# A change to a kernel

A Trainium2 kernel in raw Bass. Each change is traced through the code before it is run; then its result is given, and at the end why.

## The inputs

From the reference program:

~~~python
D_MODEL = 1024
BATCH = 1
SEQ = 512
DEPTH = 1
GRID_W = 64
CTX_LEN = 256
MIX_WIDTH = D_MODEL
POOL_WIDTH = MIX_WIDTH // 2
N_POOL_GROUPS = 4
POOL_GROUP_DIM = POOL_WIDTH // N_POOL_GROUPS
POOL_WINDOWS = (2, 4, 8, 16)
ATTN_WIDTH = MIX_WIDTH - POOL_WIDTH
N_HEADS = 8
HEAD_DIM = ATTN_WIDTH // N_HEADS
NA_KH = 8
NA_KW = 16
NA_QB = 16
NA_KB = 32
NA_NCB = GRID_W // NA_QB
D_FF = 4 * D_MODEL
N_MOD = 6
EPS = 1e-6
N_MEM = 256
MLA_HEADS = 4
QK_NOPE = 128
QK_ROPE = 64
QK_HEAD = QK_NOPE + QK_ROPE
V_HEAD = 128
Q_LORA = 384
KV_LORA = 256
ROPE_THETA = 10000.0
Q_BLOCK = 128
HG_HEADS = 4
HG_DK = 128
HG_DV = 128
HG_CHUNK = 64
MEM_HEADS = 4
MEM_HEAD_DIM = 128
MLA_WIDTH = MLA_HEADS * V_HEAD
HG_KWIDTH = HG_HEADS * HG_DK
HG_WIDTH = HG_HEADS * HG_DV
MEM_WIDTH = MEM_HEADS * MEM_HEAD_DIM
MIX_WIDTH_2 = MLA_WIDTH + HG_WIDTH + MEM_WIDTH
D_FF_2 = -(-8 * D_MODEL // (3 * 256)) * 256
IN_WIDTH = Q_LORA + KV_LORA + QK_ROPE + 2 * HG_KWIDTH + 2 * HG_WIDTH + MEM_WIDTH
def setup_inputs(seed=0):
    out = dict(first_inputs(seed))
    for name, value in second_inputs(seed + 1).items():
        if name != "x":
            out[name + "_2"] = value
    return out
def setup_inputs(seed=0):
    import zlib
    import numpy as np
    out = dict(_drawn_inputs(seed))
    spreads = {}
    factors = {'rpb': 8.0,
     'q_a_norm_2': 3.98,
     'mla_q_norm_2': 4.108,
     'mla_k_norm_2': 4.073,
     'hg_lb_logits_2': 8.0,
     'hg_out_norm_2': 4.307,
     'mem_q_norm_2': 3.57,
     'mla_out_norm_2': 3.622,
     'mem_out_norm_2': 3.83,
     'norm_ffn_2': 2.766}
    for name, (base, spread) in spreads.items():
        noise = np.random.default_rng([zlib.crc32(name.encode()), seed]).standard_normal(out[name].shape)
        drawn = base * np.exp(spread * noise) if base else spread * noise
        out[name] = __import__('jax').numpy.asarray(drawn.astype(out[name].dtype))
    for name, factor in factors.items():
        out[name] = (out[name] * factor).astype(out[name].dtype)
    return out
~~~

## The kernel

This version passes the check below. Parts that the changes do not touch are left out, as marked.

~~~python
import itertools
from collections import namedtuple
import numpy as np
import concourse.bass as bass
from concourse import mybir
F32 = mybir.dt.float32
F32R = mybir.dt.float32r
U8 = mybir.dt.uint8
I32 = mybir.dt.int32
ALU = mybir.AluOpType
ACT = mybir.ActivationFunctionType
AX = mybir.AxisListType.X
EPS = 1e-6
NEG = -1e30
NRAW = 4
NHL = 3
CB = 8
# ... lines 18 to 20 left out
    at = 0
# ... lines 22 to 30 left out
O_ID, O_PERM, O_NA, O_CAUSAL, O_INVF, NCST = 0, 128, 256, 1024, 1152, 1153
WIDE = {"w_in": (12, 16), "w_mem_kv_2": (4, 8), "w_in_2": (14, 18), "w_ukv_2": (4, 8)}
HALF = {"w_mlp_out": 16, "w_down_2": 11, "w_out_2": 4}
def plan_weights():
# ... lines 35 to 37 left out
    def wide(name, m0, ks):
        plan.extend((name, k, m0 + j, False) for k in ks for j in range(4))
# ... lines 40 to 61 left out
        tile("w_out", m, range(8))
# ... lines 63 to 68 left out
            tile("w_mlp_in", 16 * half + m, range(8))
# ... lines 70 to 79 left out
    for m in (4, 5, 0, 1, 2, 3):
        tile("w_uq_2", m, range(3))
# ... lines 82 to 90 stand in the diff
            group([("w_gate_2", 0), ("w_up_2", 0), ("w_gate_2", 1), ("w_up_2", 1)], range(8))
        for m in range(2 if half == 0 else 0, 11):
            tile("w_gate_2", 11 * half + m, range(8))
# ... lines 94 to 102 left out
def _wide(name, m):
    lo, hi = WIDE.get(name, (0, 0))
# ... lines 105 to 107 left out
    for at, b in enumerate(PLAN):
# ... lines 109 to 114 left out
    for at, b in enumerate(PLAN):
# ... lines 116 to 123 left out
PLACE, SPLIT, COUNT, RAISED, ROWS = _tables()
SPLIT_AT = list(SPLIT)
def done(name, k, m):
    return COUNT[PLACE[name, k, m]]
def chunk_done(i):
# ... lines 129 to 137 stand in the diff
    def wait_ge(self, sem, value):
        if value > self.met.get(sem.name, 0):
            self.engine.wait_ge(sem, value)
            self.met[sem.name] = value
SIGNALS = (
# ... lines 143 to 150 left out
    "scores biased top expd recip scaled turned turned_sb weighed attended "
    "mix y y_sq m_sq k_mem v_mem post xt_sum "
    "mk_sq mk_n relu relu_sq y_half y_full lb_v lb_a "
    "post2 add2_v add2_g f_raw sig gate kk q_raw q_silu qk masks angle trig vt_a vt_v "
# ... lines 155 to 161 stand in the diff
    n = [0, *itertools.accumulate(stages.values())]
    return namedtuple("Before", stages)(*n[:-1])
SQ = before(x=8, c=8, xt=8, f=8, h3=8, lat=5, om=4, x2=12)
ADD_V = before(c=7, m=7, h3=7)
ADD_G = before(x=7, y=7, f=7, lat=3, om=3, x2=10)
HI = before(h1=8, hc=8, mix=8, hm=8, h2=8, b=32, h3=8, lat=5, ml=4, h4=8, fb=22)
# ... lines 168 to 170 left out
LO = before(b=32, h3=8, lat=5, ml=4, h4=8, fb=22)
# ... lines 172 to 185 left out
def _steps():
# ... lines 187 to 189 left out
    for i in range(19):
        dense = i in (0, 1, 2, 4, 5, 6, 8, 9, 12, 13, 18)
        steps.append(Step(False, d if dense else None, None, i))
# ... lines 193 to 198 stand in the diff
    def turn(*tiles):
        nonlocal n
        for t in tiles:
            of[t] = n % 7
# ... lines 203 to 209 left out
    for half in range(2):
        turn(*(("w_mlp_in", 16 * half + m) for m in range(16)))
        turn(*(("w_mlp_out", 8 * half + m) for m in range(8)))
    turn(*(("w_in_2", m) for m in (10, 11, 12, 13, 6, 7, 8, 9)), *(("vt", i) for i in range(4)))
# ... lines 214 to 222 stand in the diff
        for m in range(11):
            turn(("w_gate_2", 11 * half + m), ("w_up_2", 11 * half + m))
        turn(*(("w_down_2", 8 * half + m) for m in range(8)))
    return of
BANK = _banks()
def build(nc, xt, xn, ctxt, memt, pos, wall, vec, cst, invc, hmask, rpbw, poolw, out):
# ... lines 229 to 232 left out
    K = 1024
    base = 16512
    def at(name, offset, shape, dt=F32):
        return nc.alloc_sbuf_tensor_at(name, shape, dt, offset=base + offset)
    xT = at("xT", 0, [128, 8, 512])
# ... lines 238 to 242 left out
    tm = [at("tmp", (88 + 2 * i) * K, [128, 512]) for i in range(4)]
    rs = [at("rs", (96 + 2 * i) * K, [128, 512]) for i in range(2)]
    acc = [at("acc", (100 + 2 * i) * K, [128, 512]) for i in range(2)]
    t0 = 104 * K
    cs = at("cst", t0, [128, NCST])
# ... lines 248 to 252 left out
    eps = at("eps", t0 + 6432, [128, 1])
# ... lines 254 to 259 stand in the diff
    xc = vE[:, :, :].rearrange("p a (b t) -> p (a b) t", t=256)
    qT = at("qT", R + 24 * K, [128, 4, 512])
    kT = at("kT", R + 32 * K, [128, 4, 512])
# ... lines 263 to 276 left out
    kvM = at("kvM", R, [128, 4, 512])
# ... lines 278 to 280 left out
    xm = at("xm", R + 24 * K, [128, 8, 256])
    hmH = at("hmH", R + 32 * K, [128, 8, 256], F32R)
    hmL = at("hmL", R + 40 * K, [128, 8, 256], F32R)
# ... lines 284 to 291 stand in the diff
    lf = at("lf", Z + 16 * K, [128, 4, 512])
    vt = at("vt", Z + 24 * K, [128, 4, 512])
    hm = at("hm", Z + 32 * K, [128, 8, 128], U8)
    qM = at("qM", Z + 33 * K, [128, 4, 512])
    PX = [at("PX", Z + (41 + 4 * i) * K, [128, 2, 512]) for i in range(2)]
    AA = [at("AA", Z + (49 + 2 * i) * K, [128, 512]) for i in range(2)]
    EE = [[at("EE", Z + (53 + 4 * w + 2 * i) * K, [128, 512]) for i in range(2)] for w in range(2)]
# ... lines 299 to 312 stand in the diff
    vl = at("vl", Z + 24 * K, [128, 4, 512])
# ... lines 314 to 322 stand in the diff
    bl = [hL[:, j, :] for j in range(8)] + [mlL[:, j, :] for j in range(3)]
    bank = [nc.alloc_psum_tensor(f"bank{i}", [128, 512], F32)[:, :] for i in range(8)]
    STAT = bank[7]
    def vc(name, j=0):
        p = VEC[name][0] + j
        return vecs[:, p:p + 1]
# ... lines 329 to 347 left out
    NA = namedtuple("NA", "n base w sc pt o P PT scale")
    near = NA(32, 0, lambda i: 512, lambda i: 4 + i % 3, lambda i: 2 + i % 2, lambda i: i // 8 % 2, P1, PT1, 1.0)
    memory = NA(16, MEM0, lambda i: 256, lambda i: i % 2, lambda i: 2, lambda i: 3, P2, PT2, 128.0 ** -0.5)
    latent = NA(16, LAT0, lambda i: 128 * (i % 4 + 1), lambda i: (0, 1, 6)[i % 3], lambda i: 2, lambda i: 3, P3, PT3, 192.0 ** -0.5)
    def tensor_program():
        pe = Queue(nc.tensor)
        matmul, transpose = nc.tensor.matmul, nc.tensor.transpose
        freed = [None] * 8
# ... lines 356 to 359 left out
        def weights(name, k, m, width=1):
# ... lines 361 to 363 left out
            lo, hi = p % CB * 128, (p % CB + width) * 128
# ... lines 365 to 369 left out
        def tile(name, m, ks, outs, part=None):
# ... lines 371 to 380 left out
        def group(tiles, ks, x, outs, beside=None):
# ... lines 382 to 391 left out
        def rows(name, m0, ks, tokens, outs, beside=None):
# ... lines 393 to 404 left out
        def statistic(name, parts, n=512):
            o = claim(7)
            for i, (sq, lo, hi) in enumerate(parts):
                mm = matmul(o[:, 0:n], ones[lo:hi, :], sq, start=i == 0, stop=i == len(parts) - 1)
            mm.then_inc(s.summed, 1)
            freed[7] = s.root, logged(name)
# ... lines 411 to 539 left out
            tile("w_out", m, range(8), [(claim(BANK["w_out", m]), MX)])
# ... lines 541 to 560 left out
        freed[7] = s.root, logged("pre_mlp")
# ... lines 562 to 573 left out
                tile("w_mlp_in", m, range(8), [(claim(BANK["w_mlp_in", m]), X2)])
# ... lines 575 to 679 left out
        def query_head(h):
            lo = 64 * (h % 2)
            pe.wait_ge(s.qn_sq, h + 1)
            pe.wait_ge(s.qp_sq, h // 2 + 1)
            statistic(f"q{h}", [(tm[2 + h % 2][:, :], 0, 128), (qsq[lo:lo + 64, h // 2, :], lo, lo + 64)])
        def key_head(h):
            pe.wait_ge(s.kn_sq, h + 1)
            pe.wait_ge(s.k_sq, 1)
            statistic(f"k{h}", [(tm[2 + h % 2][:, :], 0, 128), (krs[0:64, :], 0, 64)])
        def value_rows(n):
            outs = [claim(BANK["vl", 2 * n + i]) for i in range(2)]
            for k in range(2):
                w_h, w_l, raise_ = weights("w_ukv_2", k, 4, 4)
                x_h, x_l, sem, value = CK(k)
                pe.wait_ge(sem, value)
                for i, o in enumerate(outs):
                    t = slice(256 * n + 128 * i, 256 * n + 128 * i + 128)
                    mm = products(o, x_h[:, t], x_l[:, t], w_h, w_l, k == 0, k == 1)
            if n == 0:
                mm.then_inc(s.vl_mm, 1)
            else:
                mm.then_inc(s.product, 1)
            for i in range(2):
                freed[BANK["vl", 2 * n + i]] = (s.vl_a if i else s.vl_v), n + 1
# ... lines 704 to 708 left out
        def dense(d):
# ... lines 710 to 739 left out
            elif d < 34:
                h = d - 30
                tile("w_uq_2", h, range(3), [(claim(BANK["w_uq_2", h]), CQ)])
# ... lines 743 to 765 stand in the diff
                b = BANK["part", i]
# ... lines 767 to 772 stand in the diff
                pe.wait_ge(s.mq_n, h + 1)
# ... lines 774 to 786 left out
        def latent_item(i):
            if i < latent.n:
                h, nb = divmod(i, 4)
                lo, n = 64 * (h % 2), 128 * (nb + 1)
# ... lines 791 to 796 left out
            if 0 <= i - 3 < latent.n:
# ... lines 798 to 801 left out
                pe.wait_ge(s.vl_v, 2)
# ... lines 803 to 809 stand in the diff
                next(r0)
                next(r1)
            if step.piece is not None:
# ... lines 813 to 825 stand in the diff
            ms = [11 * half + m for m in range(11)]
            if half == 0:
                tiles = [("w_gate_2", 0), ("w_up_2", 0), ("w_gate_2", 1), ("w_up_2", 1)]
                group(tiles, range(8), X4, [claim(BANK[t]) for t in tiles])
                pe.wait_ge(s.add_g, ADD_G.x2 + 10)
# ... lines 831 to 835 left out
                tile("w_gate_2", m, range(8), [(claim(BANK["w_gate_2", m]), X4)])
# ... lines 837 to 841 left out
            for m in range(8):
                b = BANK["w_down_2", 8 * half + m]
                tile("w_down_2", m, range(11 * half, 11 * half + 11), [(claim(b), XB)])
                freed[b] = s.x_out, 8 * half + m + 1
    def scalar_program():
        act = Queue(nc.scalar)
# ... lines 848 to 856 stand in the diff
                act.wait_ge(raw_in[c % NRAW], 16 * (c // NRAW + 1))
                if i >= NHL:
                    act.wait_ge(s.product, chunk_done(i - NHL))
                activation(wH[i % NHL][:, 0:n], raw[c % NRAW][:, 0:n], ACT.Copy).then_inc(s.w_hi, 1)
                split_n += 1
# ... lines 862 to 864 left out
        def copy(dst, src, sem, scale=None):
            if scale is None:
                activation(dst, src, ACT.Copy).then_inc(sem, 1)
            else:
                activation(dst, src, ACT.Copy, scale=scale).then_inc(sem, 1)
# ... lines 870 to 877 left out
        def square(dst, src, sem):
            activation(dst, src, ACT.Square).then_inc(sem, 1)
# ... lines 880 to 956 left out
        def near_out(i):
# ... lines 958 to 962 left out
            activation(tm[0][:, :].rearrange("p (r c) -> p c r", c=64),
                       bank[near.o(i)].rearrange("p (c r) -> p c r", r=8), ACT.Copy).then_inc(s.attended, 1)
            act.wait_ge(s.attended, n + 1)
            copy(hH[:, 4 + n, :], tm[0][:, :], s.hi)
        act.wait_ge(s.rest_g, REST.hc + 4)
        for i in range(near.n + 3):
# ... lines 969 to 974 left out
            if i % 4 == 1 and i < 16:
# ... lines 976 to 981 stand in the diff
            b = bank[BANK["w_out", m]]
            copy(y[:, m, :], b, s.y)
# ... lines 984 to 1038 left out
        def hidden(m):
            act.wait_ge(s.product, done("w_mlp_in", 7, m))
            act.wait_ge(s.lo, LO.b + max(0, m - 2))
# ... lines 1042 to 1046 left out
            activation(t, bank[BANK["w_mlp_in", m]], ACT.Relu).then_inc(s.relu, 1)
            act.wait_ge(s.relu_sq, m + 1)
            if m == 16:
                act.wait_ge(s.product, done("w_mlp_out", 15, 7))
# ... lines 1051 to 1058 stand in the diff
                activation(lb[:, 2, :], lb[:, 2, :], ACT.Exp).then_inc(s.lb_a, 1)
            for m in range(8):
# ... lines 1061 to 1109 left out
        for h in range(4):
# ... lines 1111 to 1117 left out
            activation(kq[:, h, 1, :], kq[:, h, 1, :], ACT.Silu).then_inc(s.q_silu, 1)
        for k in range(8):
            ahead("w_in_2", k, 14)
# ... lines 1121 to 1129 stand in the diff
        ring = turns()
        def recurrence(which):
            ee, px = EE[which], PX[which]
            for n, h in enumerate((which, which + 2)):
                mm0, px0, v0, ex0, a0, g0 = 11 * n, 7 * n, 5 * n, 9 * n, 3 * n, 10 * n
                act.wait_ge(s.gate, 3 * h + 3)
# ... lines 1136 to 1203 left out
        def dense(d):
            if d < 28:
                ahead("w_in_2", 4 * (d % 2) + 3, BESIDE[d // 2])
            elif d < 30:
                ahead("w_uq_2", 2, 4 + d - 28)
            elif d < 34:
# ... lines 1210 to 1219 stand in the diff
                m = d // 2 - 1
# ... lines 1221 to 1226 left out
            if d == 20:
                act.wait_ge(s.kg, 1)
# ... lines 1229 to 1252 left out
            if 34 <= d < 38:
# ... lines 1254 to 1260 stand in the diff
                else:
                    act.wait_ge(s.product, done("w_ukv_2", 1, 7))
                i = 1 if d == 39 else 3
                copy(vl[:, i, :], bank[BANK["vl", i]], s.vl_a, col[:, i:i + 1])
            if d == 46:
                act.wait_ge(s.add_g, ADD_G.om + 3)
# ... lines 1267 to 1271 left out
        def memory_out(i):
# ... lines 1273 to 1277 left out
            act.wait_ge(s.attended, 4 + h + 1)
# ... lines 1279 to 1281 left out
            else:
                if h == 1:
                    act.wait_ge(s.summed, summed("hg2"))
                else:
                    act.wait_ge(s.add_g, ADD_G.om + h - 1)
                square(tm[0][:, :], oM[:, h, :], s.sq)
        def latent_out(i):
# ... lines 1289 to 1307 stand in the diff
                exponent(a, i)
# ... lines 1309 to 1313 left out
        for step in STEPS:
# ... lines 1315 to 1317 left out
            if step.piece is not None:
                dense(step.piece)
            if step.memory is not None:
                attend(memory, step.memory, memory_out)
# ... lines 1322 to 1332 stand in the diff
            copy(gH[:, m, :], xT[:, m, :], s.hi, vc("norm_ffn_2", m))
# ... lines 1334 to 1341 left out
        def gate(m):
            act.wait_ge(s.ga, m + 1)
            activation(tm[m % 4][:, :], tm[m % 4][:, :], ACT.Silu).then_inc(s.silu_g, 1)
        def joined(m):
            act.wait_ge(s.gu, m + 1)
            if m == 0:
                act.wait_ge(s.product, done("w_out_2", 3, 7))
            if m == 11:
                act.wait_ge(s.product, done("w_down_2", 10, 7))
            copy(bh[m % 11], tm[m % 4][:, :], s.hi)
        for half in range(2):
# ... lines 1353 to 1358 stand in the diff
                gate(m)
# ... lines 1360 to 1365 left out
    def vector_program():
        dve = Queue(nc.vector)
        tt, ts, stt = nc.vector.tensor_tensor, nc.vector.tensor_scalar, nc.vector.scalar_tensor_tensor
        late_n = 0
        def rest(low, src, high, sem):
            tt(low, src, high.bitcast(F32), ALU.subtract).then_inc(sem, 1)
# ... lines 1372 to 1446 left out
        def window(g):
            w = (2, 4, 8, 16)[g]
            n = POOL_STEPS[g - 1] if g else 0
            src, length, step, i = up[:, g, :], 528, 1, 0
            dve.wait_ge(s.u, g + 1)
            dve.wait_ge(s.pad, 2)
            while step < w:
# ... lines 1454 to 1456 left out
                src, length, step, i, n = pa[i % 2], length - step, 2 * step, i + 1, n + 1
            lo = w // 2
# ... lines 1459 to 1514 left out
        stt(out=coef[:, 3, :], in0=mod[:, 32:40, 0], scalar=1.0, in1=vcs("g_pre_mlp"), op0=ALU.add,
            op1=ALU.mult).then_inc(s.coef_b, 1)
# ... lines 1517 to 1544 left out
        for j in range(9):
            if j < 8:
                if j >= 2:
                    dve.wait_ge(s.rest_g if j % 2 else s.rest_v, REST.h2 + j // 2)
                tt(tm[j % 2][:, :], xT[:, j, :], rs[0][:, :], ALU.mult).then_inc(s.mult, 1)
            if j:
                i = j - 1
                t = tm[i % 2][:, :]
                dve.wait_ge(s.hi, HI.h2 + i + 1)
                dve.wait_ge(s.mult, MULT.h2 + i + 1)
                ts(t, t, coef[:, 3, i:i + 1], mod[:, 24 + i, 0:1], ALU.mult, ALU.add).then_inc(s.full, 1)
# ... lines 1556 to 1561 stand in the diff
                dve.wait_ge(s.relu, m + 1)
                tt(t, t, t, ALU.mult).then_inc(s.relu_sq, 1)
# ... lines 1564 to 1569 stand in the diff
                dve.wait_ge(s.lb_v, 1)
                tt(lb[:, 1, :], l0, lb[:, 0, :], ALU.subtract).then_inc(s.lb_v, 1)
                tt(lb[:, 2, :], l1, lb[:, 0, :], ALU.subtract).then_inc(s.lb_v, 1)
                dve.wait_ge(s.lb_a, 2)
                tt(lb[:, 0, :], lb[:, 1, :], lb[:, 2, :], ALU.add).then_inc(s.lb_v, 1)
# ... lines 1575 to 1579 left out
                ts(lb[:, 2, :], lb[:, 3, :], -1.0, 1.0, ALU.mult, ALU.add).then_inc(s.lb_v, 1)
# ... lines 1581 to 1618 left out
        for h in range(4):
            dve.wait_ge(s.sig, h + 1)
            dve.wait_ge(s.lb_v, 7)
            ts(lf[:, h, :], lf[:, h, :], lb[:, 2, h:h + 1], lb[:, 3, h:h + 1], ALU.mult, ALU.add).then_inc(s.gate, 1)
            dve.wait_ge(s.gate, 3 * h + 1)
            ts(kq[:, h, 0, :], lf[:, h, :], -1.0, 1.0, ALU.mult, ALU.add).then_inc(s.gate, 1)
            ts(lf[:, h, :], lf[:, h, :], 2.0 ** -63, None, ALU.max).then_inc(s.gate, 1)
        for h in range(4):
            dve.wait_ge(s.product, done("w_in_2", 7, 6 + h))
            tt(kq[:, h, 1, :], bank[BANK["w_in_2", 6 + h]], rsx[:, :], ALU.mult).then_inc(s.q_raw, 1)
            dve.wait_ge(s.q_silu, h + 1)
            ts(kq[:, h, 1, :], kq[:, h, 1, :], 128.0 ** -0.5, None, ALU.mult).then_inc(s.qk, 1)
        for i in range(2):
# ... lines 1632 to 1663 stand in the diff
        r_mm, r_cp, r_px, r_v = (s.r0_mm, s.r1_mm), (s.r0_cp, s.r1_cp), (s.r0_px, s.r1_px), (s.r0_v, s.r1_v)
# ... lines 1665 to 1746 left out
        def query_head(h):
            lo, r_ = 64 * (h % 2), rh[h % 2]
            dve.wait_ge(s.root, rooted(f"q{h}"))
            dve.wait_ge(s.qn, h + 1)
            stt(out=qn[:, h, :], in0=qn[:, h, :], scalar=vc("mla_q_n"), in1=r_[:, :], op0=ALU.mult,
                op1=ALU.mult).then_inc(s.q_n, 1)
            pp = qp[lo:lo + 64, h // 2, :]
            dve.wait_ge(s.rope, 3 * (h // 2) + 6)
            tt(pp, pp, r_[lo:lo + 64, :], ALU.mult).then_inc(s.q_n, 1)
        def key_head(h):
            lo, r_ = 64 * (h % 2), rh[h % 2]
            dve.wait_ge(s.root, rooted(f"k{h}"))
            dve.wait_ge(s.kn, h + 1)
            stt(out=kn[:, h, :], in0=kn[:, h, :], scalar=vc("mla_k_n"), in1=r_[:, :], op0=ALU.mult,
                op1=ALU.mult).then_inc(s.k_n, 1)
            dve.wait_ge(s.rope, 3)
            tt(kp[lo:lo + 64, h // 2, :], kg[lo:lo + 64, :], r_[lo:lo + 64, :], ALU.mult).then_inc(s.k_n, 1)
        def dense(d):
# ... lines 1765 to 1785 left out
            if 31 <= d < 35:
                h = d - 31
                dve.wait_ge(s.product, done("w_uq_2", 2, h))
                tt(qn[:, h, :], bank[BANK["w_uq_2", h]], rs[1][:, :], ALU.mult).then_inc(s.qn, 1)
# ... lines 1790 to 1794 left out
            if 35 <= d < 39:
                h = d - 35
                dve.wait_ge(s.product, done("w_ukv_2", 1, h))
                dve.wait_ge(s.root, rooted("lk"))
                dve.wait_ge(s.mix2, h + 1)
                tt(kn[:, h, :], bank[BANK["w_ukv_2", h]], rs[0][:, :], ALU.mult).then_inc(s.kn, 1)
# ... lines 1801 to 1807 stand in the diff
                    dve.wait_ge(s.col_sb, 1)
# ... lines 1809 to 1816 stand in the diff
                tt(xT[:, m, :], xT[:, m, :], bank[BANK["part", i]], ALU.add).then_inc(s.part, 1)
            if d == 46:
                dve.wait_ge(s.root, rooted("om"))
                for j in range(4):
                    dve.wait_ge(s.attended, 4 + j + 1)
                    stt(out=oM[:, j, :], in0=oM[:, j, :], scalar=vc("mem_out_norm_2", j), in1=tm[0][:, :], op0=ALU.mult,
                        op1=ALU.mult).then_inc(s.om_n, 1)
        def memory_item(i):
            if i < memory.n:
# ... lines 1826 to 1829 left out
                ts(small[i % 6][:, 0:1], small[i % 6][:, 0:1], memory.scale, None, ALU.mult).then_inc(s.top, 1)
            if 0 <= i - 1 < memory.n:
                normalize(memory, i - 1)
        def latent_item(i):
            if i < latent.n:
# ... lines 1835 to 1837 left out
                tt(o, o, cs[:, O_CAUSAL:O_CAUSAL + 128], ALU.add).then_inc(s.biased, 1)
                dve.wait_ge(s.biased, LAT0 + 2 * i + 1)
                top(latent, i)
                dve.wait_ge(s.biased, LAT0 + 2 * i + 2)
# ... lines 1842 to 1847 stand in the diff
                next(r0)
                next(r1)
            if step.piece is not None:
                dense(step.piece)
            if step.memory is not None:
                memory_item(step.memory)
# ... lines 1854 to 1871 stand in the diff
                op0=ALU.mult, op1=ALU.subtract).then_inc(s.lo, 1)
        dve.wait_ge(s.root, rooted("ffn"))
        for half in range(2):
            for m in range(11 * half, 11 * half + 11):
                t = tm[m % 4][:, :]
                dve.wait_ge(s.product, done("w_gate_2", 7, m))
                if m >= 4:
                    dve.wait_ge(s.hi, HI.fb + m - 3)
                elif m >= 2:
                    dve.wait_ge(s.add_g, ADD_G.x2 + 10)
                tt(t, bank[BANK["w_gate_2", m]], rsx[:, :], ALU.mult).then_inc(s.ga, 1)
                dve.wait_ge(s.gm, m + 1)
                dve.wait_ge(s.product, done("w_up_2", 7, m))
                tt(t, t, bank[BANK["w_up_2", m]], ALU.mult).then_inc(s.gu, 1)
                dve.wait_ge(s.hi, HI.fb + m + 1)
                dve.wait_ge(s.gu, m + 1)
                rest(bl[m % 11], t, bh[m % 11], s.lo)
            for m in range(8):
                dve.wait_ge(s.product, done("w_down_2", 11 * half + 10, m))
                tt(xT[:, m, :], xT[:, m, :], bank[BANK["w_down_2", 8 * half + m]], ALU.add).then_inc(s.x_out, 1)
    def gpsimd_program():
# ... lines 1893 to 1901 stand in the diff
                pool.wait_ge(s.w_hi, i + 1)
                tt(wL[i % NHL][:, 0:n], raw[c % NRAW][:, 0:n], wH[i % NHL][:, 0:n].bitcast(F32),
                   ALU.subtract).then_inc(s.w_lo, 1)
                split_n += 1
        def rest(low, src, high, sem):
            tt(low, src, high.bitcast(F32), ALU.subtract).then_inc(sem, 1)
        def add_squares(sums, j, there, first):
            pool.wait_ge(there, first + j + 1)
            tt(sums, sums, tm[2 + j % 2][:, :], ALU.add).then_inc(s.add_g, 1)
        for j in range(1, 8):
            if j > 1:
                pool.wait_ge(s.add_g, ADD_G.x + j - 1)
# ... lines 1914 to 1936 left out
        def bias(h):
# ... lines 1938 to 1941 left out
            for n, j0 in enumerate((16, 8, 0)):
                src = bra[h % 2][:, :].rearrange("p (j f) -> p j f", f=15)[:, 16 - j0:48 - j0, 0:8][:, ::-1, ::-1]
                tt(bms[h % 2][:, n, :].rearrange("p (j f) -> p j f", f=8), src,
                   cs[:, O_NA + 256 * n:O_NA + 256 * n + 256].rearrange("p (j f) -> p j f", f=8),
                   ALU.add).then_inc(s.bias, 1)
# ... lines 1947 to 1950 left out
        for i in range(near.n + 3):
            if i % 8 == 2 and i > 2:
                n = i // 8 - 1
                pool.wait_ge(s.hi, HI.mix + MIXED[4 + n])
# ... lines 1955 to 1960 stand in the diff
                rest(hL[:, g, :], up[:, g, 0:512], hH[:, g, :], s.mix)
# ... lines 1962 to 1964 left out
        for m in range(1, 8):
            ahead("w_out", 7, m)
            if m == 5:
                for j in (1, 3, 5, 7):
                    pool.wait_ge(s.hi, HI.hm + j + 1)
                    rest(hmL[:, j, :], tm[1][:, 0:256], hmH[:, j, :], s.rest_g)
            if m > 1:
                pool.wait_ge(s.add_g, ADD_G.y + m - 1)
# ... lines 1973 to 1977 left out
        for j in (1, 3, 5, 7):
            pool.wait_ge(s.full, FULL.h2 + j + 1)
            pool.wait_ge(s.hi, HI.h2 + j + 1)
# ... lines 1981 to 1987 stand in the diff
                if half and m:
                    if m > 1:
                        pool.wait_ge(s.add_g, ADD_G.f + m - 1)
                    add_squares(acc[0][:, :], m, s.sq, SQ.f)
        for j in range(8):
            if j % 2:
                pool.wait_ge(s.post2, j + 1)
# ... lines 1995 to 2012 stand in the diff
            ee, aa, px = EE[which], AA[which], PX[which]
            for n, h in enumerate((which, which + 2)):
# ... lines 2015 to 2019 left out
                for l in range(LEVELS):
                    m = 1 << l
                    pool.wait_ge(r_ex[which], ex0 + 2 + l)
                    pool.wait_ge(s.kk, h + 1)
# ... lines 2024 to 2036 left out
        def mixed_low(j, src):
            pool.wait_ge(s.mix2_hi, j + 1)
            rest(hL[:, j, :], src, hH[:, j, :], s.mix2)
        def dense(d):
            if d < 28:
                ahead("w_in_2", 4 * (d % 2) + 3, BESIDE[d // 2])
            elif d < 30:
                ahead("w_uq_2", 2, 4 + d - 28)
            elif d < 34:
# ... lines 2046 to 2055 stand in the diff
                    pool.wait_ge(s.add_g, ADD_G.lat + 1)
                sums = acc[1 if d == 19 else 0][:, :]
                tt(sums, sums, tm[3 if d == 15 else 2][:, :], ALU.add).then_inc(s.add_g, 1)
            if 31 <= d < 35:
                h = d - 31
                pool.wait_ge(s.qn, h + 1)
                if h >= 2:
                    pool.wait_ge(s.summed, summed(f"q{h - 2}"))
                tt(tm[2 + h % 2][:, :], qn[:, h, :], qn[:, h, :], ALU.mult).then_inc(s.qn_sq, 1)
# ... lines 2065 to 2088 left out
        for step in STEPS:
# ... lines 2090 to 2099 left out
        for m in range(8):
            ahead("w_out_2", 3, m)
            if m:
                if m > 1:
                    pool.wait_ge(s.add_g, ADD_G.x2 + 3 + m - 1)
# ... lines 2105 to 2110 stand in the diff
                if m >= 2:
                    ahead("w_gate_2", 7, m)
                pool.wait_ge(s.silu_g, m + 1)
                tt(t, t, rsx[:, :], ALU.mult).then_inc(s.gm, 1)
# ... lines 2115 to 2172 left out
def _constants():
# ... lines 2174 to 2191 left out
    for g, w in enumerate((2, 4, 8, 16)):
        lo = w // 2
# ... lines 2194 to 2217 left out
    mats.update(w_in_2=w2, w_uq_2=uq, w_ukv_2=ukv)
# ... lines 2219 to 2259 left out
~~~

## The check

Each version is built for the chip and then run in the instruction-level simulator with its race detector on. The run must end, and the outputs must be finite and agree with the reference within bounds. A version can fail by a data race, a semaphore race, a deadlock, NaN or inf, wrong values, a read of memory that it has not written, or a refusal by the build. The simulator fills memory that was never written with NaN and refuses most reads of bytes that still belong to an earlier tile. The race detector takes semaphore waits and drains, with what follows from them, as order. Queue order serves between TensorE's matmuls and transposes, except in the row-tile case below; on another engine it does not order a compute instruction's write after an earlier compute instruction's read, whatever the distance. It also counts as data races, when nothing orders them, two engines on one PSUM bank and 32-partition quadrant, reads included; two matmuls from different row tiles of one tiling mode into one bank and quadrant; and two Pool instructions in which different Q7 cores both read or both write the same 16 partitions, the cores being counted from each operand's start partition. A wait on an engine's compute instruction covers its earlier compute instructions. Most reads of SBUF or PSUM bytes last written under another tensor's name are refused, padding included.

## Change 1, to the kernel above

~~~diff
--- before.py
+++ after.py
@@ -82,9 +82,10 @@
     plan.extend([None] * 6)
     for m in range(4):
         tile("w_ukv_2", m, range(2))
-    wide("w_ukv_2", 4, range(2))
     for third in (1, 2, 0):
         for m in range(8):
+            if third == 1 and m == 2:
+                wide("w_ukv_2", 4, range(2))
             tile("w_out_2", m, range(4 * third, 4 * third + 4))
     for half in range(2):
         if half == 0:
@@ -129,9 +130,9 @@
     return COUNT[SPLIT_AT[i] * CB + CB - 1]
 def number(name, k, m):
     return SPLIT[PLACE[name, k, m] // CB]
-def reach(name, k, m):
+def reach(name, k, m, chunks=NHL):
     n, c = number(name, k, m), PLACE[name, k, m] // CB
-    return sum(SPLIT_AT[i] < c + NRAW for i in range(min(n + NHL, len(SPLIT))))
+    return sum(SPLIT_AT[i] < c + NRAW for i in range(min(n + chunks, len(SPLIT))))
 class Queue:
     def __init__(self, engine):
         self.engine, self.met = engine, {}
@@ -155,7 +156,7 @@
     "r0_mm r0_cp r0_px r0_v r0_ex r0_a r0_g r1_mm r1_cp r1_px r1_v r1_ex r1_a r1_g "
     "mq mq_sq mq_n gg om_n gg_silu gg_n "
     "lat qp qp_sq qp_g kg k_sq kg_g rope_mm rope qn qn_sq q_n kn kn_sq k_n col col_sb vl_mm vl_a vl_v "
-    "mix2_hi mix2 part ol_n x2 ga silu_g gm gu x_out"
+    "mix2_hi mix2 part x2_s x2 ga silu_g gm gu x_out"
 ).split()
 Signals = namedtuple("Signals", SIGNALS)
 def before(**stages):
@@ -193,6 +194,7 @@
         d += dense
     return steps + [Step(False, d_, None, None) for d_ in range(d, 57)]
 STEPS = _steps()
+PART = {d: i for i, d in enumerate([39, 40, *range(42, 56)])}
 KS = (0, 64, 192, 256)
 def _banks():
     of, n = {}, 0
@@ -214,9 +216,9 @@
     n = 0
     beside = [("w_in_2", m) for m in BESIDE] + [("rope", 2)] + [("w_uq_2", m) for m in (4, 5, 0, 1)]
     beside += [("rope", 0), ("w_uq_2", 2), ("rope", 1), ("w_uq_2", 3)]
-    beside += [("w_ukv_2", m) for m in range(4)] + [("vl", i) for i in range(4)]
+    beside += [("w_ukv_2", m) for m in range(4)] + [("vl", 0), ("vl", 1), ("part", 0), ("part", 1), ("vl", 2), ("vl", 3)]
     of.update((t, 4 + i % 3) for i, t in enumerate(beside))
-    of.update((("part", i), 4 + i % 2) for i in range(16))
+    of.update((("part", i), 4 + i % 2) for i in range(2, 16))
     n = 0
     turn(*(("w_out_2", m) for m in range(8)))
     for half in range(2):
@@ -254,6 +256,9 @@
     small = [at("small", t0 + 6464 + 32 * i, [128, 4]) for i in range(6)]
     R = t0 + 6656
     macc = at("macc", R + 88 * K, [128, 1024])
+    turns_, angle = [at("angle", R + (88 + 2 * i) * K, [128, 512]) for i in range(2)]
+    cosT = at("cosT", R + 93 * K, [128, 512])
+    sinT = at("sinT", R + 95 * K, [128, 512])
     hcH = at("hcH", R, [128, 8, 256], F32R)
     hcL = at("hcL", R + 8 * K, [128, 8, 256], F32R)
     vE = at("vE", R + 16 * K, [128, 4, 512])
@@ -284,8 +289,6 @@
     bH = at("bH", R + 24 * K, [128, 16, 512], F32R)
     bL = at("bL", R + 56 * K, [128, 16, 512], F32R)
     rsx = at("rsx", R + 8 * K, [128, 512])
-    cosT = at("cosT", R + 10 * K, [128, 512])
-    sinT = at("sinT", R + 12 * K, [128, 512])
     oM = at("oM", R + 22 * K, [128, 4, 512])
     Z = R + 30 * K
     kq = at("kq", Z, [128, 4, 2, 512])
@@ -299,14 +302,14 @@
     gg = at("gg", Z, [128, 4, 512])
     P2 = [at("P", Z + (53 + i) * K, [128, 256]) for i in range(3)]
     PT2 = [at("PTs", Z + (56 + i) * K, [128, 256]) for i in range(2)]
-    c32 = [at("c", (R + 14 * K + 2 * i * K) if i < 4 else Z + 61 * K, [128, 512]) for i in range(5)]
+    c32 = [at("c", R + (14 + 2 * i if i < 4 else 10) * K, [128, 512]) for i in range(5)]
     cH = [at("cH", Z + (8 + 2 * i if i < 4 else 41) * K, [128, 512], F32R) for i in range(5)]
     cL = [at("cL", Z + (24 + 2 * i if i < 4 else 43) * K, [128, 512], F32R) for i in range(5)]
-    kg = at("kg", Z + 63 * K, [128, 512])
-    krs = at("krs", Z + 65 * K, [128, 512])
+    kg = at("kg", R + 12 * K, [128, 512])
+    krs = at("krs", Z + 61 * K, [128, 512])
     qp = at("qp", Z + 45 * K, [128, 2, 512])
     qsq = at("qsq", Z + 49 * K, [128, 2, 512])
-    rh = [at("rh", Z + (58 + 3 * i) * K, [128, 512]) for i in range(2)]
+    rh = [at("rh", at_, [128, 512]) for at_ in (Z + 58 * K, R + 10 * K)]
     qn = at("qn", R + 14 * K, [128, 4, 512])
     kn = at("kn", Z, [128, 4, 512])
     kp = at("kp", Z + 16 * K, [128, 2, 512])
@@ -314,9 +317,8 @@
     col = at("col", Z + 32 * K, [128, 4])
     P3 = [at("P", Z + (33 + 2 * i) * K, [128, 512]) for i in range(3)]
     PT3 = [at("PTs", Z + (20 + 2 * i) * K, [128, 512]) for i in range(2)]
-    oL = kvM
-    mlH = at("mlH", Z, [128, 4, 512], F32R)
-    mlL = at("mlL", Z + 8 * K, [128, 4, 512], F32R)
+    mlH = at("mlH", R, [128, 4, 512], F32R)
+    mlL = at("mlL", Z + 53 * K, [128, 4, 512], F32R)
     gH = at("gH", Z + 16 * K, [128, 8, 512], F32R)
     gL = at("gL", Z + 32 * K, [128, 8, 512], F32R)
     bh = [hH[:, j, :] for j in range(8)] + [mlH[:, j, :] for j in range(3)]
@@ -743,23 +745,14 @@
                 freed[BANK["w_uq_2", h]] = s.qn, h + 1
                 if h in (1, 2):
                     swap_halves(h - 1, qp[:, h - 1, :], s.qp_g, h)
-                if h == 3:
-                    query_head(0)
             elif d < 38:
                 h = d - 34
                 tile("w_ukv_2", h, range(2), [(claim(BANK["w_ukv_2", h]), CK)])
                 freed[BANK["w_ukv_2", h]] = s.kn, h + 1
-                if h < 3:
-                    query_head(h + 1)
-                else:
-                    key_head(0)
-            elif d < 40:
-                value_rows(d - 38)
-                key_head(d - 37)
+            elif d in (38, 41):
+                value_rows(0 if d == 38 else 1)
             elif d < 56:
-                i = d - 40
-                if d == 40:
-                    key_head(3)
+                i = PART[d]
                 if d == 45:
                     pe.wait_ge(s.add_g, ADD_G.om + 3)
                     statistic("om", [(acc[0][:, :], 0, 128)])
@@ -767,6 +760,11 @@
                 lo = 4 if i < 8 else 8
                 tile("w_out_2", i % 8, range(lo, lo + 4), [(claim(b), MM)])
                 freed[b] = s.part, i + 1
+        def head_statistics(d):
+            if 33 <= d < 37:
+                query_head(d - 33)
+            if 37 <= d < 41:
+                key_head(d - 37)
         def memory_item(i):
             if i < memory.n:
                 h, nb = divmod(i, 4)
@@ -803,7 +801,7 @@
                 weigh(latent, i - 3, bank[3][:, 128 * nb:128 * nb + 128],
                       [vl[:, n, 128 * h:128 * h + 128] for n in range(nb + 1)])
                 if nb == 3:
-                    freed[3] = s.attended, 8 + h + 1
+                    freed[3] = s.lo, LO.ml + h + 1
         r0, r1 = recurrence(0), recurrence(1)
         for step in STEPS:
             if step.recurrence:
@@ -813,13 +811,15 @@
                 dense(step.piece)
             if step.memory is not None:
                 memory_item(step.memory)
+                head_statistics(step.piece)
             if step.latent is not None:
                 latent_item(step.latent)
-        pe.wait_ge(s.add_g, ADD_G.x2 + 3)
-        statistic("ol", [(acc[0][:, :], 0, 128)])
         for m in range(8):
             tile("w_out_2", m, range(4), [(claim(BANK["w_out_2", m]), MM)])
-            freed[BANK["w_out_2", m]] = s.x2, m + 1
+            freed[BANK["w_out_2", m]] = s.x2_s, m + 1
+            if m == 0:
+                pe.wait_ge(s.add_g, ADD_G.x2 + 3)
+                statistic("ol", [(acc[0][:, :], 0, 128)])
         def X4(k):
             return gH[:, k, :], gL[:, k, :], s.lo, LO.h4 + k + 1
         for half in range(2):
@@ -848,9 +848,9 @@
         activation = nc.scalar.activation
         split_n = 0
         held = [None] * 4
-        def ahead(name, k, m):
+        def ahead(name, k, m, chunks=NHL):
             nonlocal split_n
-            while split_n < reach(name, k, m):
+            while split_n < reach(name, k, m, chunks):
                 i = split_n
                 c = SPLIT_AT[i]
                 n = sum(b is not None for b in PLAN[c * CB:c * CB + CB]) * 128
@@ -976,6 +976,8 @@
                 g = i // 4
                 act.wait_ge(s.pool_y, g + 1)
                 copy(hH[:, g, :], up[:, g, 0:512], s.hi)
+            if i in (10, 18, 26):
+                ahead("w_out", (i - 10) // 4, 0, 1)
         def mixer_tile(m):
             ahead("w_out", 7, m)
             act.wait_ge(s.product, done("w_out", 7, m))
@@ -1051,8 +1053,13 @@
             copy(bH[:, m % 16, :], t, s.hi)
         for half in range(2):
             for m in range(16 * half, 16 * half + 16):
-                ahead("w_mlp_in", 7, 3 if m < 4 else m)
+                ahead("w_mlp_in", 7, max(m, 4))
                 hidden(m)
+                if m == 20:
+                    act.wait_ge(s.angle, 11)
+                    activation(sinT[:, :], sinT[:, :], ACT.Sin).then_inc(s.trig, 1)
+                    activation(cosT[:, :], cosT[:, :], ACT.Sin).then_inc(s.trig, 1)
+                    nc.scalar.preload_act_table_set("natural_log_exp_and_others")
             if half:
                 act.wait_ge(s.lb_v, 3)
                 activation(lb[:, 1, :], lb[:, 1, :], ACT.Exp).then_inc(s.lb_a, 1)
@@ -1121,9 +1128,6 @@
         act.wait_ge(s.product, done("w_in_2", 7, 17))
         for i in (1, 3):
             copy(vt[:, i, :], bank[BANK["vt", i]], s.vt_a)
-        act.wait_ge(s.angle, 11)
-        activation(sinT[:, :], sinT[:, :], ACT.Sin).then_inc(s.trig, 1)
-        activation(cosT[:, :], cosT[:, :], ACT.Sin).then_inc(s.trig, 1)
         nc.scalar.preload_act_table_set("natural_log_exp_and_others")
         r_mm, r_px, r_v = (s.r0_mm, s.r1_mm), (s.r0_px, s.r1_px), (s.r0_v, s.r1_v)
         r_ex, r_a, r_g = (s.r0_ex, s.r1_ex), (s.r0_a, s.r1_a), (s.r0_g, s.r1_g)
@@ -1210,10 +1214,12 @@
                 ahead("w_uq_2", 2, d - 30)
             elif d < 38:
                 ahead("w_ukv_2", 1, d - 34)
-            elif d < 40:
+            elif d == 38:
+                ahead("w_out_2", 7, 0)
+            elif d == 41:
                 ahead("w_ukv_2", 1, 7)
             elif d < 56:
-                ahead("w_out_2", 7 if d < 48 else 11, d % 8)
+                ahead("w_out_2", 7 if d < 48 else 11, PART[d] % 8)
             if d % 2 == 0 and 4 <= d <= 10:
                 query_root(d // 2 - 2)
             if d % 2 == 0 and 2 <= d <= 8:
@@ -1254,7 +1260,7 @@
                 head_root(f"q{d - 34}", d - 34)
             if 38 <= d < 42:
                 head_root(f"k{d - 38}", d - 34)
-            if d in (39, 40):
+            if d in (39, 42):
                 if d == 39:
                     act.wait_ge(s.vl_mm, 1)
                     act.wait_ge(s.col_sb, 1)
@@ -1289,19 +1295,19 @@
             h, nb = divmod(i, 4)
             if nb < 3:
                 return
+            o = bank[latent.o(i)]
             act.wait_ge(s.weighed, LAT0 + i + 1)
-            copy(oL[:, h, :], bank[latent.o(i)], s.attended)
-            act.wait_ge(s.attended, 8 + h + 1)
+            copy(mlH[:, h, :], o, s.hi, vc("mla_out_norm_2", h))
             if h == 0:
                 act.wait_ge(s.summed, summed("om"))
-                square(acc[0][:, :], oL[:, 0, :], s.sq)
+                square(acc[0][:, :], o, s.sq)
             else:
                 t = 2 + h % 2
                 if h == 1:
                     act.wait_ge(s.summed, summed("k3"))
                     held[2] = held[3] = None
                 room(t)
-                square(tm[t][:, :], oL[:, h, :], s.sq)
+                square(tm[t][:, :], o, s.sq)
                 held[t] = s.add_g, ADD_G.x2 + h
         def attend(a, i, out_):
             if i < a.n:
@@ -1322,11 +1328,8 @@
             if step.latent is not None:
                 attend(latent, step.latent, latent_out)
         ahead("w_out_2", 3, 0)
-        act.wait_ge(s.vl_v, 2)
+        act.wait_ge(s.qn, 4)
         root("ol", 512, rs[1])
-        for j in range(4):
-            act.wait_ge(s.ol_n, j + 1)
-            copy(mlH[:, j, :], oL[:, j, :], s.hi)
         for m in range(8):
             ahead("w_out_2", 3, m)
             act.wait_ge(s.x2, m + 1)
@@ -1353,6 +1356,7 @@
             if half == 0:
                 ahead("w_up_2", 7, 1)
                 root("ffn", 1024, rsx)
+                ahead("w_gate_2", 7, 2)
             for m in range(11 * half, 11 * half + 11):
                 if m >= 2:
                     ahead("w_gate_2", 7, m)
@@ -1556,6 +1560,34 @@
                 if i % 2 == 0:
                     dve.wait_ge(s.full, FULL.h2 + i + 1)
                     rest(hL[:, i, :], t, hH[:, i, :], s.rest_v)
+        def angles():
+            TWO_PI = 6.283185307179586
+            C1 = 6.28125
+            C2 = float(np.float32(np.round((TWO_PI - C1) * 2.0 ** 21) / 2.0 ** 21))
+            C3 = float(np.float32(TWO_PI - C1 - C2))
+            MAGIC = 12582912.0
+            LIM = 3.1415925
+            nn, ang = turns_[:, :], angle[:, :]
+            dve.wait_ge(s.pos_in, 16)
+            dve.wait_ge(s.mod_sum, 4)
+            dve.wait_ge(s.cst_in, 16)
+            ts(ang, cosT[:, :].bitcast(I32), cs[:, O_INVF:O_INVF + 1], None, ALU.mult).then_inc(s.angle, 1)
+            dve.wait_ge(s.angle, 1)
+            ts(nn, ang, 1.0 / TWO_PI, MAGIC, ALU.mult, ALU.add).then_inc(s.angle, 1)
+            dve.wait_ge(s.angle, 2)
+            ts(nn, nn, MAGIC, None, ALU.subtract).then_inc(s.angle, 1)
+            for n, c in enumerate((C1, C2, C3)):
+                dve.wait_ge(s.angle, 3 + n)
+                stt(out=ang, in0=nn, scalar=-c, in1=ang, op0=ALU.mult, op1=ALU.add).then_inc(s.angle, 1)
+            dve.wait_ge(s.angle, 6)
+            ts(nn, ang, TWO_PI / 4, None, ALU.add).then_inc(s.angle, 1)
+            dve.wait_ge(s.angle, 7)
+            ts(cosT[:, :], nn, TWO_PI / 2, -TWO_PI, ALU.is_gt, ALU.mult).then_inc(s.angle, 1)
+            dve.wait_ge(s.angle, 8)
+            tt(cosT[:, :], cosT[:, :], nn, ALU.add).then_inc(s.angle, 1)
+            dve.wait_ge(s.angle, 9)
+            ts(cosT[:, :], cosT[:, :], LIM, -LIM, ALU.min, ALU.max).then_inc(s.angle, 1)
+            ts(sinT[:, :], ang, LIM, -LIM, ALU.min, ALU.max).then_inc(s.angle, 1)
         for half in range(2):
             for m in range(16 * half, 16 * half + 16):
                 t = tm[m % 3][:, :]
@@ -1564,6 +1596,8 @@
                 dve.wait_ge(s.hi, HI.b + m + 1)
                 dve.wait_ge(s.relu_sq, m + 1)
                 rest(bL[:, m % 16, :], t, bH[:, m % 16, :], s.lo)
+                if m == 19:
+                    angles()
             if half:
                 l0, l1 = vcs("lb0"), vcs("lb1")
                 tt(lb[:, 0, :], l0, l1, ALU.max).then_inc(s.lb_v, 1)
@@ -1632,32 +1666,6 @@
             dve.wait_ge(mask_in[i], 16)
             nc.vector.tensor_copy(hm[:, 4 * i:4 * i + 4, :].rearrange("p l t -> p (l t)"),
                                   tm[i][:, :]).then_inc(s.masks, 1)
-        TWO_PI = 6.283185307179586
-        C1 = 6.28125
-        C2 = float(np.float32(np.round((TWO_PI - C1) * 2.0 ** 21) / 2.0 ** 21))
-        C3 = float(np.float32(TWO_PI - C1 - C2))
-        MAGIC = 12582912.0
-        LIM = 3.1415925
-        nn, ang = tm[2][:, :], tm[3][:, :]
-        dve.wait_ge(s.pos_in, 16)
-        dve.wait_ge(s.cst_in, 16)
-        ts(ang, cosT[:, :].bitcast(I32), cs[:, O_INVF:O_INVF + 1], None, ALU.mult).then_inc(s.angle, 1)
-        dve.wait_ge(s.angle, 1)
-        ts(nn, ang, 1.0 / TWO_PI, MAGIC, ALU.mult, ALU.add).then_inc(s.angle, 1)
-        dve.wait_ge(s.angle, 2)
-        ts(nn, nn, MAGIC, None, ALU.subtract).then_inc(s.angle, 1)
-        for n, c in enumerate((C1, C2, C3)):
-            dve.wait_ge(s.angle, 3 + n)
-            stt(out=ang, in0=nn, scalar=-c, in1=ang, op0=ALU.mult, op1=ALU.add).then_inc(s.angle, 1)
-        dve.wait_ge(s.angle, 6)
-        ts(nn, ang, TWO_PI / 4, None, ALU.add).then_inc(s.angle, 1)
-        dve.wait_ge(s.angle, 7)
-        ts(cosT[:, :], nn, TWO_PI / 2, -TWO_PI, ALU.is_gt, ALU.mult).then_inc(s.angle, 1)
-        dve.wait_ge(s.angle, 8)
-        tt(cosT[:, :], cosT[:, :], nn, ALU.add).then_inc(s.angle, 1)
-        dve.wait_ge(s.angle, 9)
-        ts(cosT[:, :], cosT[:, :], LIM, -LIM, ALU.min, ALU.max).then_inc(s.angle, 1)
-        ts(sinT[:, :], ang, LIM, -LIM, ALU.min, ALU.max).then_inc(s.angle, 1)
         dve.wait_ge(s.product, done("w_in_2", 7, 17))
         for i in (0, 2):
             nc.vector.tensor_copy(vt[:, i, :], bank[BANK["vt", i]]).then_inc(s.vt_v, 1)
@@ -1801,7 +1809,7 @@
                 query_head(h)
             if 39 <= d < 43:
                 key_head(d - 39)
-            if d in (39, 40):
+            if d in (39, 42):
                 i = 0 if d == 39 else 2
                 if d == 39:
                     dve.wait_ge(s.vl_mm, 1)
@@ -1809,8 +1817,8 @@
                 else:
                     dve.wait_ge(s.product, done("w_ukv_2", 1, 7))
                 ts(vl[:, i, :], bank[BANK["vl", i]], col[:, i:i + 1], None, ALU.mult).then_inc(s.vl_v, 1)
-            if 41 <= d < 57:
-                i = d - 41
+            if d - 1 in PART:
+                i = PART[d - 1]
                 m = i % 8
                 dve.wait_ge(s.product, done("w_out_2", 7 if i < 8 else 11, m))
                 dve.wait_ge(s.part, max(0, i - 7))
@@ -1842,6 +1850,11 @@
                 ts(small[i % 6][:, 0:1], small[i % 6][:, 0:1], latent.scale, None, ALU.mult).then_inc(s.top, 1)
             if 0 <= i - 1 < latent.n:
                 normalize(latent, i - 1)
+            if i >= 6 and i % 4 == 2:
+                h = i // 4 - 1
+                dve.wait_ge(s.hi, HI.ml + h + 1)
+                stt(out=mlL[:, h, :], in0=bank[3], scalar=vc("mla_out_norm_2", h), in1=mlH[:, h, :].bitcast(F32),
+                    op0=ALU.mult, op1=ALU.subtract).then_inc(s.lo, 1)
         r0, r1 = recurrence(0), recurrence(1)
         for step in STEPS:
             if step.recurrence:
@@ -1854,18 +1867,13 @@
             if step.latent is not None:
                 latent_item(step.latent)
         dve.wait_ge(s.root, rooted("ol"))
-        for j in range(4):
-            dve.wait_ge(s.attended, 8 + j + 1)
-            stt(out=oL[:, j, :], in0=oL[:, j, :], scalar=vc("mla_out_norm_2", j), in1=rs[1][:, :], op0=ALU.mult,
-                op1=ALU.mult).then_inc(s.ol_n, 1)
-        for j in range(4):
-            dve.wait_ge(s.hi, HI.ml + j + 1)
-            dve.wait_ge(s.ol_n, j + 1)
-            rest(mlL[:, j, :], oL[:, j, :], mlH[:, j, :], s.lo)
         for m in range(8):
+            t = tm[m % 2][:, :]
             dve.wait_ge(s.product, done("w_out_2", 3, m))
+            tt(t, bank[BANK["w_out_2", m]], rs[1][:, :], ALU.mult).then_inc(s.x2_s, 1)
             dve.wait_ge(s.part, 9 + m)
-            tt(xT[:, m, :], xT[:, m, :], bank[BANK["w_out_2", m]], ALU.add).then_inc(s.x2, 1)
+            dve.wait_ge(s.x2_s, m + 1)
+            tt(xT[:, m, :], xT[:, m, :], t, ALU.add).then_inc(s.x2, 1)
             dve.wait_ge(s.hi, HI.h4 + m + 1)
             dve.wait_ge(s.x2, m + 1)
             stt(out=gL[:, m, :], in0=xT[:, m, :], scalar=vc("norm_ffn_2", m), in1=gH[:, m, :].bitcast(F32),
@@ -1893,9 +1901,9 @@
         pool = Queue(nc.gpsimd)
         tt = nc.gpsimd.tensor_tensor
         split_n = 0
-        def ahead(name, k, m):
+        def ahead(name, k, m, chunks=NHL):
             nonlocal split_n
-            while split_n < reach(name, k, m):
+            while split_n < reach(name, k, m, chunks):
                 i = split_n
                 c = SPLIT_AT[i]
                 n = sum(b is not None for b in PLAN[c * CB:c * CB + CB]) * 128
@@ -1955,6 +1963,8 @@
                 rest(hL[:, 4 + n, :], tm[0][:, :], hH[:, 4 + n, :], s.mix)
             if i % 4 == 1 and i < 28:
                 bias(i // 4 + 1)
+            if i in (10, 18, 26):
+                ahead("w_out", (i - 10) // 4, 0, 1)
             if i % 4 == 1 and i < 16:
                 g = i // 4
                 pool.wait_ge(s.hi, HI.mix + MIXED[g])
@@ -1981,7 +1991,9 @@
             rest(hL[:, j, :], tm[1][:, :], hH[:, j, :], s.rest_g)
         for half in range(2):
             for m in range(16 * half, 16 * half + 16):
-                ahead("w_mlp_in", 7, 3 if m < 4 else m)
+                ahead("w_mlp_in", 7, max(m, 4))
+                if m == 16:
+                    nc.gpsimd.dma_start(cosT[:, :].bitcast(I32), pos.partition_broadcast(128)).then_inc(s.pos_in, 16)
             for m in range(8):
                 for k in range(16 * half, 16 * half + 16):
                     ahead("w_mlp_out", k, m)
@@ -1995,18 +2007,17 @@
                 tt(xT[:, j, :], xT[:, j, :], y[:, j, :], ALU.add).then_inc(s.add2_g, 1)
                 ahead("w_in_2", j - 1, 10)
         ahead("w_in_2", 7, 13)
-        pool.wait_ge(s.post2, 8)
-        pool.wait_ge(s.add2_v, 4)
-        nc.gpsimd.dma_start(cosT[:, :].bitcast(I32), pos.partition_broadcast(128)).then_inc(s.pos_in, 16)
         for h in range(4):
             ahead("w_in_2", 7, 6 + h)
-            if h == 0:
+            if h:
                 pool.wait_ge(s.root, rooted("h3"))
-                for g in range(4):
-                    pool.wait_ge(s.gate, 3 * g + 2)
-                    tt(kq[:, g, 0, :], kq[:, g, 0, :], rsx[:, :], ALU.mult).then_inc(s.kk, 1)
+                pool.wait_ge(s.gate, 3 * h - 1)
+                tt(kq[:, h - 1, 0, :], kq[:, h - 1, 0, :], rsx[:, :], ALU.mult).then_inc(s.kk, 1)
         for k in range(8):
             ahead("w_in_2", k, 14)
+            if k == 0:
+                pool.wait_ge(s.gate, 11)
+                tt(kq[:, 3, 0, :], kq[:, 3, 0, :], rsx[:, :], ALU.mult).then_inc(s.kk, 1)
         r_mm, r_v = (s.r0_mm, s.r1_mm), (s.r0_v, s.r1_v)
         r_ex, r_g = (s.r0_ex, s.r1_ex), (s.r0_g, s.r1_g)
         def recurrence(which):
@@ -2046,10 +2057,12 @@
                 ahead("w_uq_2", 2, d - 30)
             elif d < 38:
                 ahead("w_ukv_2", 1, d - 34)
-            elif d < 40:
+            elif d == 38:
+                ahead("w_out_2", 7, 0)
+            elif d == 41:
                 ahead("w_ukv_2", 1, 7)
             elif d < 56:
-                ahead("w_out_2", 7 if d < 48 else 11, d % 8)
+                ahead("w_out_2", 7 if d < 48 else 11, PART[d] % 8)
             if d in (13, 15, 19):
                 pool.wait_ge(s.sq, SQ.lat + (2, 3, 5)[(13, 15, 19).index(d)])
                 if d == 15:
@@ -2105,6 +2118,7 @@
                 add_squares(acc[1][:, :], m, s.sq, SQ.x2 + 4)
         ahead("w_up_2", 7, 1)
         pool.wait_ge(s.root, rooted("ffn"))
+        ahead("w_gate_2", 7, 2)
         for half in range(2):
             for m in range(11 * half, 11 * half + 11):
                 t = tm[m % 4][:, :]
~~~

### Trace

1. Hunks in order.
- Plan: the wide `w_ukv_2` blocks move behind `w_out_2` tiles 0 and 1 of third 1.
- `reach`/`ahead`: gain `chunks`.
- Signals: `ol_n` out, `x2_s` in.
- `PART`: dense index to part index.
- Banks: `part` 0 and 1 join the rotation over banks 4 to 6.
- Placement: `turns_`, `angle` at R+88K and R+90K; `cosT`, `sinT` at R+93K and R+95K; `c32[4]` and `rh[1]` at R+10K; `kg` at R+12K; `krs` at Z+61K; `mlH` at R; `mlL` at Z+53K; `oL` gone.
- Tensor: value rows at d=38 and 41, head statistics after the memory item, `freed[3]` on `s.lo`, "ol" statistic after output tile 0.
- Scalar: earlier `w_out` splits, Sin at m=20, value copies at 39 and 42, `latent_out` reads bank 3 directly, new `rs[1]` guard.
- Vector: `angles()` after m=19, new `mlL` subtraction from bank 3, scaled x2 through `tm[m % 2]`.
- Pool: position DMA at m=16, `kk` spread out, look-ahead changes.

2. Space. `cosT` and `sinT` end at R+97K. In bytes: 16512 + 106496 + 6656 + 99328 = 228992, against 224*1024 = 229376. The old `krs` at Z+65K ended at the same byte. This fits.

3. Weight stream. Name the chunks A = `w_ukv_2` 0..3 (8 blocks), B = `w_out_2` m 0,1 (8), C = wide (8), D = m 2,3, then E, F. With A aligned, all stay aligned. Can value rows at d=38 find C? At d=34..37 `ahead("w_ukv_2", 1, ...)` reaches A+2 = C, so yes. At d=38 `ahead("w_out_2", 7, 0)` reaches D, which needs `chunk_done(A)`, given at d=37. At d=41 E needs B, whose second tile is d=40. At d=42 F needs C, whose `product` comes from `value_rows(1)` at d=41. Products are raised as B's two tiles then C, the plan order. No cycle.

4. Banks. The `beside` indices give `w_ukv_2` 3 = 26 (bank 6), vl0 = 27 (4), vl1 = 28 (5), part0 = 29 (6), part1 = 30 (4), vl2 = 31 (5), vl3 = 32 (6), part2 = 4, part3 = 5. Part0 waits `kn` 4 (vector d=38). Part1 waits `vl_v` 1 (d=39). Vl2 waits `vl_a` 1. Vl3 at d=41 waits `part` 1, from vector d=40 by `if d - 1 in PART`. Part2 waits `part` 2 from d=41. Part3 at d=43 waits `vl_v` 2 from d=42. These close.

5. Head statistics. Query heads stay at d=33..36 and key heads at 37..40, only behind the memory item of the same step. The consumer `head_root(f"q{d - 34}", ...)` runs one step later. The memory step lines are partly left out; the 11 dense pieces among 19 latent steps and the end at 56 fit memory steps d=24..42, all with a piece. No failure follows from the printed lines.

6. Angles. The DMA into `cosT` at pool m=16 follows `ahead("w_mlp_in", 7, 16)`, whose split waits tie it behind MLP products. The vector engine waits `pos_in` 16 and `mod_sum` 4 before touching the `macc` bytes, writes `angle` and `turns_` before reading them, and waits `angle` between dependent instructions: 1, 2, 3, 4, 5, 6, 7, 8, 9. Scalar waits 11 after `hidden(20)`; `hidden(20)` needs `relu_sq` 21, which the vector engine raises after `angles()`, needing only pool's DMA. No cycle. The following Relu needs no particular set: the Trainium skill's ScalarE page says relu is in every set.

7. Pool `kk`. For h=1, 2, 3 the waits are gate 2, 5, 8, the write of `kq[:, h-1, 0, :]` (3(h-1)+2); the last waits 11. Each is a weaker demand than the removed loop.

8. Look-ahead. `ahead("w_out", (i - 10) // 4, 0, 1)` passes k = 0, 2, 4 and m = 0, so only chunks of the opening group of tiles 0 to 3, not later tiles. For `w_mlp_in` m=4 and `w_gate_2` m=2, the furthest chunk waits the end of the opening four-tile group, which needs no output of the waiting engine's next instructions. No deadlock.

9. Moved buffers. `rh[1]` over `c32[4]`: the root write at d=35 follows the q1 statistic, behind products that consumed the latents. `mlH` takes over the place of `oL`/`kvM`, first written at latent step 6, after memory ended. `rs[1]` guard: `qn` 4 covers the vector reads up to that instruction, and root "ol" also follows `summed`.

10. Latent output. Scalar does:
`copy(mlH[:, h, :], o, s.hi, vc("mla_out_norm_2", h))`, then `square(acc[0][:, :], o, s.sq)` or `square(tm[t][:, :], o, s.sq)`, with `o = bank[latent.o(i)]`, bank 3, all 128 partitions. The old square read `oL` in SBUF. Vector does, at i=6, 10, 14, 18:
`dve.wait_ge(s.hi, HI.ml + h + 1)`, then `stt(out=mlL[:, h, :], in0=bank[3], ...)`. Does anything order the vector read against the square's read of bank 3?

11. First trip, h=0. PE weighs item 3; `weighed` rises; the scalar copy raises `hi` to HI.ml+1. That releases the vector `stt`. The square waits `summed("om")`, then reads bank 3. The vector engine waits no `s.sq` there, and the square waits no `s.lo`. The wait on `hi` covers the copy and what preceded it, not the square behind it.

12. Middle trip, h=1 (i=10). Scalar waits `summed("k3")` and possibly `room(2 + h % 2)`; neither needs the vector `stt`. Earlier vector waits in the step concern scores of item 10 and softmax of item 9, before item 7's output copy. Last trip, h=3 (i=18): `i < latent.n` and `0 <= i - 1 < latent.n` are both false, so only the `hi` wait stands. The pair is unordered again.

13. Are two reads harmless? The Trainium skill's PSUM page says ScalarE-read with VectorE-read on one bank and quadrant raises `PSUM_COLLISION`, and the check counts reads. So four pairs conflict. Further, `freed[3] = s.lo, LO.ml + h + 1` names only the vector read for PE's next write; the square may be covered by later waits in left-out lines, so that is not needed.

14. Tail. `tt(t, bank, rs[1])` is waited by `x2_s` m+1 before its use, and `x2` m+1 is waited before `tm[m % 2]` returns. Applying `rs[1]` after the product is algebraically the same per-token scaling. The "ol" statistic after tile 0 blocks nothing, since tile 0 does not need the root.

15. Weighing. Weight order, banks, placement and angles close on the printed lines. The bank 3 access of scalar square against vector subtraction has no ordering on any schedule, first met at latent step 6. The forecast is a PSUM bank conflict reported as a data race.

Verdict before the run: it fails with a data race (chance of passing: 7 in 100).

### Result

The version failed with a data race.

~~~text
PsumBankConflict: PSUM bank conflict (core 0): DVE READ(bank3) and the earlier Activation READ(bank3) both use PSUM bank 3, partitions 0-31, and nothing orders them: the earlier instruction is Activation instruction #636 and engine DVE is only synchronized with Activation instructions through #635.
Prior Instruction I-8943 : ACT Activation out=[dt.float32@acc_68_set:[[512, 128], [1, 512]]] in=[dt.float32@bank3_set:[[512, 128], [1, 512]], 0, 1, 0] func=ActivationFunctionType.Square  update:S[s_sq]++1
Current Instruction I-10952 : DVE TensorScalarPtr wait:S[s_hi]>=86 out=[dt.float32r@mlL_173_set:[[2048, 128], [1, 512]]] in=[dt.float32@bank3_set:[[512, 128], [1, 512]], dt.float32@vecs_71_set+123:[[155, 128], [1, 1]], dt.float32@mlH_172_set:[[2048, 128], [1, 512]]] op0=AluOpType.mult reverse0=False op1=AluOpType.subtract reverse1=False apply_transpose=False is_tensor_scalar_addr=False is_scalar_tensor_tensor=True is_tensor_tensor_scan=False negate_second_output=False  update:S[s_lo]++1
~~~

## Trying a fix

Step 11 found this: Activation #636 is `square(acc[0][:, :], o, s.sq)`, its copy is #635, and DVE's `S[s_hi]>=86` is `HI.ml + 1`, that copy's count. The vector must also wait for the square, `SQ.x2 + h + 1`; one line in the loop covers all four heads.

~~~diff
--- before.py
+++ after.py
@@ -1854,4 +1854,5 @@
                 h = i // 4 - 1
                 dve.wait_ge(s.hi, HI.ml + h + 1)
+                dve.wait_ge(s.sq, SQ.x2 + h + 1)
                 stt(out=mlL[:, h, :], in0=bank[3], scalar=vc("mla_out_norm_2", h), in1=mlH[:, h, :].bitcast(F32),
                     op0=ALU.mult, op1=ALU.subtract).then_inc(s.lo, 1)
~~~

`SQ.x2` is 49, so the waits are 50 to 53, the first four of the twelve x2 squares. The subtraction then follows each square, and `freed[3]` on `s.lo` covers both reads before the next matmul. The squares wait for om, k3 and likely an earlier Pool addition, none of which should need the blocked subtraction. Left-out counts, or a later race over `mlL` or the tail, remain the risk. Chance of passing: 84 in 100.

The patched version passed the check.

The pass confirms the missing order at head 0 and shows no further fault in the simulator, though the patched version was not run on a chip. It cures the fault. The subtraction can no longer overlap the Square, an overlap that bank 3 forbids, and it now also stands behind the Square's own waits. Putting the Square before the copy would let the `s.hi` wait cover both reads. The forecast's k3 and Pool waits lean partly on left-out lines.

## Why change 1 failed

The deciding rule is that two engines on one PSUM bank and quadrant conflict unless ordered, reads included; the check and the Trainium skill's PSUM page both state it. Before the change the Square read `oL` in SBUF, and vector read no bank 3 here. On a chip the outputs could be wrong: that page reports wrong data measured for colliding ScalarE and VectorE reads. This kernel on a chip is not run.

The trace in hindsight. The forecast was right, and steps 10 and 11 decided it. Step 6 is false in "needing only pool's DMA": `angles()` also waits `mod_sum` 4 and `cst_in` 16. Step 7's "a weaker demand" holds only for where the waits stand, which is later in Pool's program: the thresholds 2, 5, 8 and 11 equal the removed `3 * g + 2`. Step 5's memory range d=24..42, step 8's account of the `w_out` tiles and the MLP opening group, step 9's "after memory ended" and step 12's order of the scores and softmax against the output copy lean on left-out lines. The failing run stopped at head 0, so step 13's other three pairs were not reported; their squares take the `else` branch, but they also read bank 3 behind the copy, and the vector wait is the same. The pass of the patched version settles in the simulator the doubts on weight order, banks and moved buffers.

To carry over. When a change turns an SBUF read into a direct PSUM read, list every engine's reads and writes of that bank and quadrant, and check that each pair on two engines is ordered one way or the other. A wait on an earlier copy does not cover a later read on the same queue.
